# A change to a kernel

A Trainium2 kernel in Tile. Each change is traced through the code before it is run; then its result is given, and at the end why.

## The inputs

From the reference program:

~~~python
D_MODEL = 1024
BATCH = 1
SEQ = 1024
DEPTH = 1
HEAD_DIM = 64
NA_HEADS = 8
NA_WIDTH = NA_HEADS * HEAD_DIM
NA_KH = 8
NA_KW = 16
GRID_W = 64
SWA_Q_HEADS = 8
SWA_KV_HEADS = 2
SWA_WIDTH = SWA_Q_HEADS * HEAD_DIM
SWA_KV_WIDTH = SWA_KV_HEADS * HEAD_DIM
SWA_WINDOW = 128
SWA_BLOCK = 128
ROPE_THETA = 10000.0
MIX_WIDTH = NA_WIDTH + SWA_WIDTH
LN_EPS = 1e-5
MASK_VALUE = -1e30
SECTION_WIDTHS = (NA_WIDTH, NA_WIDTH, NA_WIDTH, NA_WIDTH, SWA_WIDTH, SWA_KV_WIDTH, SWA_KV_WIDTH, SWA_WIDTH)
IN_WIDTH = sum(SECTION_WIDTHS)
SPLIT_POINTS = tuple(sum(SECTION_WIDTHS[:i + 1]) for i in range(len(SECTION_WIDTHS) - 1))
DEEPNORM_ALPHA = (2.0 * DEPTH) ** 0.25
DEEPNORM_BETA = (8.0 * DEPTH) ** -0.25
kernel_name = "hymba_natten_swa_deepnorm_encoder"
_drawn_inputs = setup_inputs
def setup_inputs(seed: int = 0) -> dict:
    key = jax.random.key(seed)
    k_x, k_in, k_rpb, k_sink, k_out, k_g, k_b = jax.random.split(key, 7)
    x = jax.random.normal(k_x, (BATCH, SEQ, D_MODEL), jnp.float32)
    col_scale = jnp.concatenate([
        jnp.ones((2 * NA_WIDTH,), jnp.float32),
        jnp.full((NA_WIDTH,), DEEPNORM_BETA, jnp.float32),
        jnp.ones((NA_WIDTH + SWA_WIDTH + SWA_KV_WIDTH,), jnp.float32),
        jnp.full((SWA_KV_WIDTH,), DEEPNORM_BETA, jnp.float32),
        jnp.ones((SWA_WIDTH,), jnp.float32),
    ])
    w_in = jax.random.normal(k_in, (DEPTH, D_MODEL, IN_WIDTH), jnp.float32) * (D_MODEL ** -0.5) * col_scale
    rel_pos_bias = 0.02 * jax.random.normal(k_rpb, (DEPTH, NA_HEADS, 2 * NA_KH - 1, 2 * NA_KW - 1), jnp.float32)
    sink_logits = 0.5 * jax.random.normal(k_sink, (DEPTH, SWA_Q_HEADS), jnp.float32)
    w_out = jax.random.normal(k_out, (DEPTH, MIX_WIDTH, D_MODEL), jnp.float32) * (MIX_WIDTH ** -0.5) * DEEPNORM_BETA
    ln_gain = 1.0 + 0.02 * jax.random.normal(k_g, (DEPTH, D_MODEL), jnp.float32)
    ln_bias = 0.02 * jax.random.normal(k_b, (DEPTH, D_MODEL), jnp.float32)
    return {"x": x, "w_in": w_in, "rel_pos_bias": rel_pos_bias, "sink_logits": sink_logits,
            "w_out": w_out, "ln_gain": ln_gain, "ln_bias": ln_bias}
def setup_inputs(seed=0):
    import zlib
    import numpy as np
    out = dict(_drawn_inputs(seed))
    spreads = {}
    factors = {'rel_pos_bias': 64.0, 'sink_logits': 64.0, 'ln_gain': 7.316, 'ln_bias': 7.415}
    for name, (base, spread) in spreads.items():
        noise = np.random.default_rng([zlib.crc32(name.encode()), seed]).standard_normal(out[name].shape)
        drawn = base * np.exp(spread * noise) if base else spread * noise
        out[name] = __import__('jax').numpy.asarray(drawn.astype(out[name].dtype))
    for name, factor in factors.items():
        out[name] = (out[name] * factor).astype(out[name].dtype)
    return out
~~~

## The kernel

This version passes the check below. Parts that the changes do not touch are left out, as marked.

~~~python
from contextlib import ExitStack
import concourse.bass as bass
import concourse.tile as tile
from concourse import mybir
from concourse.masks import make_identity
F32 = mybir.dt.float32
F32R = mybir.dt.float32r
F16 = mybir.dt.float16
I32 = mybir.dt.int32
BF16 = mybir.dt.bfloat16
AF = mybir.ActivationFunctionType
ALU = mybir.AluOpType
S = 1024
D = 1024
HD = 64
GW = 64
ROWS = 16
KT = D // 128
ALPHA = 2.0 ** 0.25
EPS = 1e-5
NEG = -1e30
PSCALE = 2.0 ** 14
QSCALE = 2.0 ** -15
LTT, LPP, BP, BH, BR, ND, NA, NX, F1 = 1, 6, 2, 9, 5, 1, 1, 6, 0.2
NSPLIT, NP = 6, 2
ORDER = ["zb0", "z0", "zb1", "kb", "qb0", "z1", "qb1", "zb2", "qb2", "k0", "qb3", "zb3", "q0", "k1", "q1",
         "k2", "q2", "k3", "q3", "z2", "z3"]
NPRO = 6
NS = 21 - NPRO
ZPRO = (0, 1, 2, 5)
ZSUM = (1, 5, 13, 14)
# ... lines 32 to 41 stand in the diff
VA_STEP = [(0, 1, 1), (0, 1, 3), (1, 0, 1), (1, 0, 3)]
WO_TAG = ("wor", "wor", "raw", "raw") + ("wr",) * 5 + ("wor", "wor", "raw", "raw", "raw", "wr", "wr")
M_AT = [105, 112, 118, 120]
WO_PRE = (9, 10, 12, 13, 14, 15)
WO_POST = (7, 8)
WO_MAX = 72
EO = (4, 5, 6, 7, 0, 1, 2, 3)
LAST = ((0, 384), (384, 128))
NPE = 384
PRE_AT = (12, 20)
WO_AT = [80, 84, 88, 92, 128, 129, 130, 131]
WO_LD = [18, 22, 26, 30, 36, 39, 42, 45, 48, 112, 116, 33, 130, 130]
WIN0 = (0, 8, 24, 40)
WINW = (24, 32, 32, 24)
NROW = (11, 12)
NKEY = tuple(12 * w for w in WINW)
BOFF = (0, 23 * WINW[0], 23 * WINW[0], 23 * (WINW[0] + WINW[1]))
BTOT = 23 * (WINW[0] + WINW[1] + WINW[3])
ROPE_PERM = list(range(0, 16)) + list(range(32, 48)) + list(range(16, 32)) + list(range(48, 64))
SWAP = list(range(16, 32)) + list(range(0, 16))
def hybrid_block(ctx, tc, xT, x, wt, wv, wo, bias, sink, gain, lbias, cos, sin, bmask, out):
# ... lines 63 to 69 stand in the diff
    ps2 = ctx.enter_context(tc.tile_pool(name="ps2", bufs=2, space=PS))
    ps1 = ctx.enter_context(tc.tile_pool(name="ps1", bufs=1, space=PS))
    def bank(tag):
        bufs = {"pj": 2, "s": 4, "t": 2}[tag]
        return (ps1 if bufs == 1 else ps2).tile([128, 512], F32, tag=tag, name=f"ps_{tag}", bufs=bufs)
# ... lines 75 to 90 stand in the diff
    identf = const.tile([128, 128], F32, name="identf")
    make_identity(nc, identf)
    vb = zp.tile([128, 8, 2, 2, HD], F16, tag="zv", name="vb", bufs=1)
    vsc = const.tile([128, 1], F32, name="vsc")
    vrs = const.tile([128, 1], F32, name="vrs")
    vscb = const.tile([128, 2], F32, name="vscb")
    invt = const.tile([128, 2], F32, name="invt")
    NT = len(ORDER)
    xsc = const.tile([128, 1], F32, name="xsc")
    xrs = const.tile([128, 1], F32, name="xrs")
    NW = NPRO + 1
    wm = const.tile([128, 2 * NPRO + NS], F32, name="wm")
    wg = const.tile([128, NW], F32, name="wg")
    wsc = const.tile([128, NW], F32, name="wsc")
    inv = const.tile([128, NW], F32, name="inv")
    sg = const.tile([128, 3], F32, name="sg")
    cs = const.tile([128, 4, 128], BF16, name="cs")
    zc = const.tile([128, 4], F32, name="zc")
    zg = const.tile([128, 1], F32, name="zg")
    msc = const.tile([128, 1], F32, name="msc")
    zcol = const.tile([128, 3], F32, name="zcol")
    wom = const.tile([128, 16], F32, name="wom")
    wog = const.tile([128, 1], F32, name="wog")
    wos = const.tile([128, 1], F32, name="wos")
    oinv = const.tile([128, 1], F32, name="oinv")
    rsg = const.tile([128, 1], F32, name="rsg")
    junk = zp.tile([128, 2048], BF16, tag="ze", name="junk", bufs=1)
    ones = const.tile([128, 128], BF16, name="ones")
    bm = const.tile([128, 384], F32, name="bm")
    sk = const.tile([128, 8], F32, name="sk")
    nsk = const.tile([128, 8], F32, name="nsk")
    raws, parts, tiles = {}, {}, {}
    def stk(kind):
        if kind == "q":
            return tiles["kq"].tile([128, S], F16, tag="qs", name="qs", bufs=4)
        return tiles["kq"].tile([128, S], F16, tag="ks", name="ks", bufs=8)
# ... lines 127 to 136 left out
    def enq(eng, fn, *deps, prio=1, after=0):
        op = Op(eng, fn, deps, prio)
        if clock["step"] is not None:
            queues[eng].append(op)
        elif after:
            events.setdefault(ran[0] + after, []).append(op.emit)
# ... lines 143 to 146 left out
    def pop(eng, n, top=1, late=0):
        q = queues[eng]
        ready = [op for op in q if op.prio <= top and all(
            d.step is not None and d.step + d.lag < clock["step"] + late for d in op.deps)]
        ready = sorted(ready, key=lambda op: op.prio)[:n]
        for op in ready:
            q.remove(op)
            op.emit()
        return len(ready)
# ... lines 156 to 163 left out
    def w_load(m):
        if m < NL:
            raw = wp.tile([128, 4, 128], F32, tag="wr", name=f"wr{m}", bufs=5)
            nc.sync.dma_start(raw, wt[m // 2, m % 2])
            raws[m] = raw
    def w_split(m):
        if m >= NH:
            return
        def hi():
            h = wp.tile([128, 4, 128], F16, tag="wh", name=f"wh{m}", bufs=4)
            l = wp.tile([128, 4, 128], F16, tag="wl", name=f"wl{m}", bufs=4)
            parts[m] = (h, l)
            nc.scalar.activation(h, raws[m], AF.Copy, scale=scale)
        def lo():
            h, l = parts[m]
            raw = raws.pop(m)
            nc.gpsimd.tensor_scalar(raw, raw, scale, 1.0, op0=ALU.mult, op1=ALU.mult)
            nc.gpsimd.tensor_sub(l, raw, h)
        g = min(m // 2, NPRO)
        scale = wsc[:, g:g + 1]
        o = enq("act", hi, load_ops.get(("w", m)), prio=0.5)
        o = enq("pool", lo, o, prio=0.5)
        w_ops[m] = o
        if m + 5 < NL:
            load_ops["w", m + 5] = enq("sp", lambda: w_load(m + 5), o)
    w_ops, stk_ops, load_ops = {}, {}, {}
    scrap = wp.tile([128, S], BF16, name="scrap", bufs=1)
# ... lines 191 to 193 left out
    def w_scan(m):
        out = scrap[:, :512]
        if m // 2 in ZPRO:
            zabs.setdefault(m // 2, len(zabs))
            out = z_abs(m // 2)[:, 512 * (m % 2):512 * (m % 2) + 512]
        nc.scalar.activation(out, raws[m].rearrange("p k c -> p (k c)"), AF.Abs, accum_out=wm[:, m:m + 1])
    def z_tree(n):
        if n in zabs:
            a = z_abs(n).rearrange("p (k c) -> p k c", c=128)
            nc.vector.tensor_add(a[:, 0:4], a[:, 0:4], a[:, 4:8])
            nc.vector.tensor_add(a[:, 0:2], a[:, 0:2], a[:, 2:4])
            nc.vector.tensor_add(cs[:, zabs[n] % 4], a[:, 0], a[:, 1])
    def w_scale(n):
        g, v = wg[:, n:n + 1], inv[:, n:n + 1]
        c, m = (2 * n, 2) if n < NPRO else (2 * NPRO, NS)
        ps = bank("t")
        if n in ZPRO:
            m = 128
            nc.tensor.matmul(ps[:, :m], ones, cs[:, zabs[n] % 4], start=True, stop=True)
        else:
            nc.tensor.matmul(ps[:, :m], ones, wm.bitcast(BF16)[:, 2 * c + 1:2 * (c + m):2], start=True, stop=True)
        nc.vector.tensor_reduce(g, ps[:, :m], axis=mybir.AxisListType.X, op=ALU.max if n >= NPRO or n in ZPRO else ALU.add)
        nc.vector.tensor_scalar_max(g, g, 2.0 ** -30)
        nc.vector.tensor_scalar(v.bitcast(I32), g.bitcast(I32), 0x7F800000, None, op0=ALU.bitwise_and)
        nc.vector.tensor_scalar(wsc[:, n:n + 1].bitcast(I32), v.bitcast(I32), 0x7F800000, None, op0=ALU.bitwise_xor)
        nc.vector.tensor_scalar(v, v, xrs, 0.5, op0=ALU.mult, op1=ALU.mult)
        nk, nq = ORDER.index("kb"), ORDER.index("qb0")
        if n >= NPRO - 1:
            i = n - NPRO + 1
            nc.vector.tensor_scalar(vscb[:, i:i + 1], v, vsc, 0.5, op0=ALU.mult, op1=ALU.mult)
            nc.vector.tensor_scalar_mul(invt[:, i:i + 1], v, 0.5)
        if n == NPRO:
            for i, (a, b) in enumerate(((nk, nq), (nk, NPRO), (NPRO, NPRO))):
                nc.vector.tensor_scalar(sg[:, i:i + 1], inv[:, a:a + 1], inv[:, b:b + 1], -0.125 / QSCALE ** 2,
                                        op0=ALU.mult, op1=ALU.mult)
            nc.vector.reciprocal(rsg, sg[:, 2:3])
# ... lines 230 to 234 left out
    def split_hl(h, l, src, scaled, eng):
        def hi():
            if scaled:
                nc.scalar.activation(h(), src, AF.Copy, scale=QSCALE)
            else:
                nc.scalar.copy(h(), src)
        def lo():
            if scaled:
                nc.vector.scalar_tensor_tensor(l(), src, QSCALE, h(), op0=ALU.mult, op1=ALU.subtract)
            else:
                (nc.gpsimd if eng == "pool" else nc.vector).tensor_sub(l(), src, h())
        return hi, lo
    def split_q(p, half, src, dep=None):
        sl = slice(512 * half, 512 * half + 512)
# ... lines 249 to 251 left out
        for j in range(2):
            a, o = slice(64 * j, 64 * j + 64), slice(64 - 64 * j, 128 - 64 * j)
            hi, lo = split_hl(lambda j=j, a=a: own("q", p, j)[a, sl], lambda j=j, o=o: own("q", p, j)[o, sl],
                              src[a], dep is None, eng)
            o1 = enq("act", hi, dep, prio=prio, after=28 if dep else 0)
            ops.append(enq(eng, lo, o1, prio=prio, after=32 if dep else 0))
            stk_ops.setdefault((p, j, half), []).append(ops[-1])
        return ops
    def split_k(p, half, src, dep=None):
        sl = slice(512 * half, 512 * half + 512)
# ... lines 262 to 264 left out
        for j in range(2):
            a, o = slice(64 * j, 64 * j + 64), slice(64 - 64 * j, 128 - 64 * j)
            hi, lo = split_hl(lambda j=j, a=a: own("kh", p, j)[a, sl], lambda j=j, a=a: own("kl", p, j)[a, sl],
                              src[a], dep is None, eng)
# ... lines 269 to 273 left out
            ops.append(o2)
# ... lines 275 to 278 left out
    def rope(ps, half):
        live = clock["step"] is not None
        sl = slice(512 * half, 512 * half + 512)
        eng, mul = ("pool", nc.gpsimd) if live else ("dve", nc.vector)
        raw = tiles["ap"].tile([128, 512], F32, tag="va", name="rp_raw", bufs=6)
        sw = tiles["ap"].tile([128, 512], F32, tag="va", name="rp_sw", bufs=6)
        o1 = enq("act", lambda: nc.scalar.activation(raw, ps, AF.Copy, scale=QSCALE), prio=0)
        o2 = enq("dve", lambda: nc.vector.stream_shuffle(sw, raw, SWAP), o1, after=2)
        o3 = enq(eng, lambda: mul.tensor_mul(raw, raw, tiles["cos"][:, sl]), o2, after=3)
        o4 = enq(eng, lambda: mul.tensor_mul(sw, sw, tiles["sin"][:, sl]), o2, after=3)
        o5 = enq(eng, lambda: mul.tensor_add(raw, raw, sw), o3, o4, after=4)
        return raw, o1, o5
    def evac(name, half, ps):
        sl = slice(512 * half, 512 * half + 512)
# ... lines 293 to 295 left out
        if kind in ("kb", "qb"):
            raw, o1, o5 = rope(ps, half)
            if kind == "kb":
                split_k("b", half, raw, o5)
            else:
                split_q(f"b{p}", half, raw, o5)
# ... lines 302 to 309 left out
        if name in ORDER[:3]:
            nc.scalar.activation(zt[e][:, sl], ps, AF.Silu, scale=inv[:, n:n + 1])
            return []
        half_inv = invt[:, 0:1] if n < NPRO else invt[:, 1:2]
        o = enq("act", lambda: nc.scalar.activation(zt[e][:, sl], ps, AF.Tanh, scale=half_inv), prio=0)
        o2 = enq("dve", lambda: nc.vector.scalar_tensor_tensor(
            zt[e][:, sl], zt[e][:, sl], 1.0, ps, op0=ALU.add, op1=ALU.mult), o, prio=0)
        stk_ops.setdefault(name, []).append(o2)
# ... lines 318 to 322 left out
    def new_group():
        if len(groups) >= 2:
            need(*groups[-2])
        return bank("pj")
    def project(name):
        n = ORDER.index(name)
        w_split(2 * n + 2)
        for half in range(2):
            ps = new_group()
            for k in range(KT):
# ... lines 333 to 335 left out
                if n + 2 < NPRO and half == 0 and k == 4:
                    w_scan(2 * n + 4)
                if n + 2 < NPRO and half == 1 and k == 0:
                    w_scan(2 * n + 5)
                if half == 0 and k == 4:
                    w_split(2 * n + 3)
                if n + 2 < NPRO and half == 1 and k == 3:
                    z_tree(n + 2)
                if n + 2 < NPRO and half == 1 and k == 7:
                    w_scale(n + 2)
                for i, (a, b) in enumerate(((h, x16h), (h, x16l), (l, x16h))):
# ... lines 347 to 349 left out
                    nc.tensor.matmul(ps, a[:, k % 4, :], mv,
                                     start=(k == 0 and i == 0), stop=(k == KT - 1 and i == 2))
                    if not (k == KT - 1 and i == 2):
                        yield
            groups.append(evac(name, half, ps))
            yield
    fill = []
    def run_to(c):
        while ran[0] < c:
            pump(1)
            ran[0] += 1
            for fn in events.pop(ran[0], ()):
                fn()
    def pump(n):
        while n > 0 and fill:
            try:
                next(fill[0])
                n -= 1
            except StopIteration:
                fill.pop(0)
    WO_SEQ = [(e, a) for a in range(2) for e in EO[:4]] + [(e, a) for e in EO[4:] for a in range(2)]
    wo_raw = {}
    def wo_scan(n):
        nc.scalar.activation(scrap[:, :512], wo_raw[n], AF.Abs, accum_out=wom[:, n:n + 1])
    ordered = ExitStack()
    with ExitStack() as vctx:
        vp = vctx.enter_context(tc.tile_pool(name="vp", bufs=2))
        vw = vctx.enter_context(tc.tile_pool(name="vw", bufs=1))
        wvh, wvl = [], []
        warm = vp.tile([128, 128], F16, name="warm", bufs=1)
        nc.vector.memset(warm, 0.0)
        ps = bank("t")
# ... lines 382 to 405 stand in the diff
                nc.scalar.copy(h[:, a:b], raw[:, a:b])
                yield
            for a, b in zip(cuts, cuts[1:]):
                nc.vector.tensor_sub(l[:, a:b], raw[:, a:b], h[:, a:b].bitcast(F32))
                yield
        def interleave(*gens):
# ... lines 412 to 534 stand in the diff
            ps = bank("s")
            nc.tensor.transpose(ps[:, :128], vg.to_broadcast([128, 128]), identf)
            nc.vector.tensor_reduce(vg, ps[:, :128], axis=AXX, op=ALU.max)
            nc.vector.tensor_scalar_max(vg, vg, 2.0 ** -60)
            nc.vector.tensor_scalar(vsc.bitcast(I32), vg.bitcast(I32), 0x7F800000, None, op0=ALU.bitwise_and)
            nc.vector.tensor_scalar_mul(vsc, vsc, 2.0 ** -14)
            nc.vector.reciprocal(vrs, vsc)
            nc.vector.tensor_scalar_mul(vsc, vsc, 1.0 / PSCALE)
        vts = {}
        def v_part(t):
            if t > 0:
                vt, v3 = vts.pop(t - 1)
                nc.vector.scalar_tensor_tensor(vt[:, :, 1, :], v3, vrs, vt[:, :, 0, :], op0=ALU.mult, op1=ALU.subtract)
                nc.vector.tensor_copy(vb[:, t - 1], vt[:, 8:10])
                nc.sync.dma_start(
# ... lines 550 to 556 stand in the diff
        sums = {}
        def sum_load(j):
            if j < NS:
                i = SUMS[j]
                sums[i] = big_tile(f"ws{i}", (128, 2, 4, 128), F32)
                nc.sync.dma_start(sums[i], wt[NPRO + i].rearrange("h p k c -> p h k c"))
        zps = {}
        def z_sum(n):
            zps[n] = bank("t")
            nc.tensor.matmul(zps[n][:, :128], ones, cs[:, zabs[n] % 4], start=True, stop=True)
        def z_max(n):
            j = ZSUM.index(n - NPRO)
            nc.vector.tensor_reduce(zc[:, j:j + 1], zps.pop(n)[:, :128], axis=AXX, op=ALU.max)
        def sum_w(j):
            i = SUMS[j]
            t, c = sums[i].rearrange("p h k c -> p (h k c)"), 2 * NPRO + i
            if i >= NS - NR:
                for h in range(2):
                    raws[2 * (NPRO + i) + h] = sums[i][:, h]
            if i in DSUM:
                nc.vector.tensor_reduce(wm[:, c:c + 1], t, axis=AXX, op=ALU.add, apply_absolute_value=True)
            elif i in ZSUM:
                n = NPRO + i
                zabs[n] = len(zabs)
                nc.scalar.activation(z_abs(n), t, AF.Abs, accum_out=wm[:, c:c + 1])
                if i == ZSUM[-1]:
                    at(ran[0] + 70, z_tree, n)
                else:
                    for d, fn in ((23, z_tree), (47, z_sum), (51, z_max)):
                        at(ran[0] + d, fn, n)
            else:
                nc.scalar.activation(scrap, t, AF.Abs, accum_out=wm[:, c:c + 1])
            sum_load(j + 4)
        def at(c, fn, *a):
            events.setdefault(c, []).append(lambda: fn(*a))
        def m_scale(i):
# ... lines 593 to 595 left out
            elif i == 1:
                z_max(n)
                nc.vector.tensor_reduce(zg, zc, axis=AXX, op=ALU.max)
            elif i in (2, 3):
                for n in ZPRO[2 * i - 4:2 * i - 2]:
                    nc.vector.tensor_max(zg, zg, wg[:, n:n + 1])
            elif i == 4:
                nc.vector.tensor_scalar_max(zg, zg, 2.0 ** -30)
                nc.vector.tensor_mul(zg, zg, gm)
            elif i == 5:
                nc.vector.tensor_mul(zg, zg, vg)
                nc.vector.tensor_scalar_mul(zg, zg, 2.0 ** 13 / 60000.0)
            elif i == 6:
                nc.vector.reciprocal(msc, zg)
                nc.vector.tensor_mul(zcol[:, 0:1], vsc, msc)
            elif i == 7:
# ... lines 612 to 619 left out
        def wo_pre(i):
            wo_scan(WO_PRE[i])
            wo_raw.pop(WO_PRE[i])
# ... lines 623 to 632 left out
        for i in range(NS):
            at(14 + 14 * i, sum_w, i)
        at(219, w_scale, NPRO)
        fill.extend(project(n) for n in ORDER[:NPRO])
        run_to(100)
    rawp = ctx.enter_context(tc.tile_pool(name="rawp", bufs=3, reuse_waits="tile"))
    actx = ExitStack()
    tiles["kq"] = actx.enter_context(tc.tile_pool(name="kq", bufs=4, reuse_waits="tile"))
    ap = actx.enter_context(tc.tile_pool(name="ap", bufs=3, reuse_waits="tile"))
# ... lines 642 to 647 left out
    def gather_v(p, b):
        w = WINW[b]
        t = ap.tile([128, 4, 256], F16, tag="va", name=f"va{p}_{b}", bufs=6)
# ... lines 651 to 653 left out
    def unit_list():
        us = []
        for p in range(4):
            for j in range(2):
                for i in range(8):
                    us.append(("b", p, j, i, i % 2 == 1))
        for p in range(4):
            for j in range(2):
                for b in range(4):
                    for half in range(2):
                        us.append(("a", p, j, (b, half), half == 1))
        return us
    units = unit_list()
    split = [ap.tile([128, 3, 2, 128], F16, name=f"split{i}", bufs=1) for i in range(NSPLIT)]
# ... lines 668 to 682 left out
    def stage_load(u, i):
        g, p, j, t, _ = u
        n, _c = geom(u)
        if g == "a":
            b, half = t
            if half == 0 and b != 2:
# ... lines 689 to 695 left out
                op = enq("pool", lambda: nc.gpsimd.tensor_scalar(bv, bv, rsg, -1.0, op0=ALU.mult, op1=ALU.mult),
# ... lines 697 to 700 left out
    def stage_qk(u):
        g, p, j, t, _ = u
        n, _c = geom(u)
        ps = bank("s")
        m, end = n, 384
        if g == "a":
# ... lines 707 to 711 left out
            bias_t, op = st.pop((u, "b"))
            need(op)
            init = 3e38
        else:
# ... lines 716 to 721 left out
            init = nsk[:, h:h + 1]
# ... lines 723 to 726 left out
        if g == "b" and t < 2:
            nc.vector.tensor_copy(s0[:, 384:385], nsk[:, h:h + 1])
        elif units.index(u) == 64:
# ... lines 730 to 732 left out
        nc.vector.tensor_tensor_reduce(sn[:, :m], ps[:, :m], bias_t, sg[:, c:c + 1], init,
                                       op0=ALU.add, op1=ALU.min, accum_out=nm)
# ... lines 735 to 737 left out
    def stage_exp(u):
        n, _c = geom(u)
        m = n + 1 if u[0] == "b" else n
        sn, nm = st.pop((u, "sn")), st.pop((u, "nm"))
        pt = st.pop((u, "ps"))
# ... lines 743 to 747 left out
        nc.scalar.activation(pt[:, :m], sn[:, :m], AF.Exp, bias=nm, scale=-1.0, accum_out=sm[:, k:k + 1])
        st[u, "p"] = pt
    def stage_tr(u):
        g, p, j, t, _ = u
        n, ch = geom(u)
        pt = st.pop((u, "p"))
        c, m = ch[0], len(ch)
        hl = split[units.index(u) % NSPLIT]
        src = pt[:, :n].rearrange("p (k c) -> p k c", c=c)
        nc.scalar.activation(hl[:, :m, 0, :c], src, AF.Copy, scale=PSCALE)
        nc.vector.scalar_tensor_tensor(hl[:, :m, 1, :c], src, PSCALE, hl[:, :m, 0, :c],
                                       op0=ALU.mult, op1=ALU.subtract)
        tr = ap.tile([128, 6, 128], F16, tag="tr", name="tr", bufs=BH)
# ... lines 761 to 765 left out
    def stage_pv(q):
        ps = st[q, "o"] = bank("t")
        for m in range(4):
# ... lines 769 to 771 left out
            tr = st.pop((u, "tr"))
# ... lines 773 to 782 left out
            for i, (a, b_) in enumerate(mms):
                nc.tensor.matmul(ps[:, HD * m:HD * m + HD], a, b_, start=(i == 0), stop=(i == len(mms) - 1))
    def stage_on(q):
        g, p, j, h = quad(q)
        ps = st.pop((q, "o"))
        ri = ap.tile([128, 4], F32, tag="ri", name="ri", bufs=4)
        nc.vector.reciprocal(ri, st.pop((q, "sm")))
        if j == 0:
            on[g, p, h] = ap.tile([128, 4, 2, HD], F32, tag="on", name="on", bufs=2)
        nc.vector.tensor_mul(on[g, p, h][:, :, j, :], ps[:, :4 * HD].rearrange("p (m e) -> p m e", e=HD),
                             ri.unsqueeze(2).to_broadcast([128, 4, HD]))
    def stage_ot(q):
# ... lines 795 to 798 left out
        ps = bank("t")
        o = on.pop((g, p, h))
        for i in range(4):
            nc.tensor.transpose(ps[:, 128 * i:128 * i + 128], o[:, i].rearrange("p h e -> p (h e)"), identf)
        if g == "b":
            z = zt[4 + p][:, 512 * h:512 * h + 512]
            nc.vector.scalar_tensor_tensor(z, ps, z_col(4 + p), z, op0=ALU.mult, op1=ALU.mult)
        else:
            for i in range(2):
                b = 2 * h + i
                z = zt[p].rearrange("p (r c) -> p r c", c=GW)[:, :, 16 * b:16 * b + 16]
                src = ps[:, 256 * i:256 * i + 256].rearrange("p (r c) -> p r c", c=16)
                nc.vector.scalar_tensor_tensor(z, src, z_col(p), z, op0=ALU.mult, op1=ALU.mult)
# ... lines 812 to 817 left out
    def pump_to(u):
        n = 0
        for k, c in enumerate(FILL_N):
# ... lines 821 to 825 left out
    def m_alloc(e, pool):
        if pool is big:
            t = big_tile(f"m{e}", (128, 2, S), F16)
        else:
            t = pool.tile([128, 2, S], F16, tag="m", name=f"m{e}", bufs=4)
# ... lines 831 to 835 left out
    def wo_max():
        nc.vector.tensor_reduce(wog, wom, axis=mybir.AxisListType.X, op=ALU.max)
    def wo_turn():
        ps = bank("t")
        nc.tensor.transpose(ps[:, :128], wog.to_broadcast([128, 128]), identf)
        wo_parts["max"] = ps
    def wo_scale(i):
        if i == 0:
            nc.vector.tensor_reduce(wog, wo_parts.pop("max")[:, :128], axis=mybir.AxisListType.X, op=ALU.max)
            nc.vector.tensor_scalar_max(wog, wog, 2.0 ** -30)
        elif i == 1:
            nc.vector.tensor_scalar(wog.bitcast(I32), wog.bitcast(I32), 0x7F800000, None, op0=ALU.bitwise_and)
            nc.vector.reciprocal(wos, wog)
        else:
            nc.vector.tensor_scalar_mul(wos, wos, 2.0 ** 14)
            nc.vector.tensor_scalar(oinv, zg, wog, 2.0 ** -14 / ALPHA, op0=ALU.mult, op1=ALU.mult)
    def wo_load(n):
        if n < 16:
            tag = WO_TAG[n]
            pool, bufs = (rawp, 3) if tag == "raw" else (wp, {"wr": 5, "wor": 2}[tag])
            raw = pool.tile([128, 512], F32, tag=tag, name=f"wor{n}", bufs=bufs)
            e, a = WO_SEQ[n]
            nc.sync.dma_start(raw, wo[e, :, 512 * a:512 * a + 512])
            wo_raw[n] = raw
    wo_ops = {}
    def wo_split(n):
        def hi():
            if n < 8:
                if n % 2 == 0:
                    wo_pair[0] = big_tile(f"wo{n}", (128, 2, 2, 512), F16)
                t = wo_pair[0][:, n % 2]
            else:
                t = tiles["fp"].tile([128, 2, 512], F16, tag="wo", name=f"wo{n}", bufs=8)
            wo_parts[n] = [t[:, 0, :], t[:, 1, :]]
            if 8 <= n < 14:
                nc.scalar.copy(wo_parts[n][0], wo_raw[n])
            else:
                nc.scalar.activation(wo_parts[n][0], wo_raw[n], AF.Copy, scale=wos)
        def lo():
            h, l = wo_parts[n]
            raw = wo_raw.pop(n)
            if 8 <= n < 14:
                (nc.vector if q == "dve" else nc.gpsimd).tensor_sub(l, raw, h)
            elif q == "dve":
                nc.vector.scalar_tensor_tensor(l, raw, wos, h, op0=ALU.mult, op1=ALU.subtract)
            else:
                nc.gpsimd.tensor_scalar(raw, raw, wos, 1.0, op0=ALU.mult, op1=ALU.mult)
                nc.gpsimd.tensor_sub(l, raw, h)
# ... lines 884 to 890 left out
    def m_queue(e):
        m_alloc(e, big)
        m_ops[e] = []
        for h in (slice(0, 512), slice(512, S)):
            o = enq("act", lambda h=h: nc.scalar.copy(mh[e][:, h], zt[e][:, h]))
            m_ops[e].append(enq("pool", lambda h=h: nc.gpsimd.tensor_sub(
# ... lines 897 to 901 left out
    def out_mms(t, a, ps, es, c=None):
        o, w = (0, 512) if c is None else LAST[c]
        ts, cs = slice(128 * t, 128 * t + 128), slice(o, o + w)
        ps = ps[:, o:o + w]
        for e in es:
# ... lines 907 to 910 left out
            for i, (lh, rh) in enumerate(((mh[e], woh), (mh[e], wol), (ml[e], woh))):
                nc.tensor.matmul(ps, lh[:, ts], rh[:, cs],
# ... lines 913 to 915 left out
    def out_head(ts, es, tag):
        for t in ts:
            if tag == "pj":
                obank[t, 0] = new_group()
                groups.append([])
            elif tag is not None:
                obank[t, 0] = bank(tag)
        for e in es:
            for t in ts:
                yield from out_mms(t, 0, obank[t, 0], [e])
    def final():
        actx.close()
        fp = ctx.enter_context(tc.tile_pool(name="fp", bufs=2, reuse_waits="tile"))
# ... lines 929 to 933 left out
        for n in range(8, 14):
            nc.gpsimd.tensor_scalar(wo_raw[n], wo_raw[n], wos, 1.0, op0=ALU.mult, op1=ALU.mult)
        for e in EO[4:]:
            m_split(e, slice(0, 512), nc.scalar.copy, nc.vector.tensor_sub)
            for n in (WO_SEQ.index((e, 0)), WO_SEQ.index((e, 1))):
                wo_split(n)
        for e in EO[4:]:
            m_split(e, slice(512, S), nc.scalar.copy, nc.vector.tensor_sub)
        gb, bb = gain_tile[0], zslot("bb")
        nc.sync.dma_start(bb, lbias.partition_broadcast(128))
        xrs, stats = {}, {}
        def x_load(t):
            if t < 8:
                xrs[t] = fp.tile([128, D], F32, tag="xr", name="xr", bufs=NX)
                nc.sync.dma_start(xrs[t], x[t])
        def residual(t, a, ps, c=None):
# ... lines 950 to 954 left out
            for n, o, w in pieces:
                xv = xrs[t][:, 512 * a + o:512 * a + o + w]
                nc.vector.scalar_tensor_tensor(xv, ps[:, o:o + w], oinv, xv, op0=ALU.mult, op1=ALU.add)
                nc.vector.bn_stats(stats[t][:, n, :], xv)
        def row_stats(t):
# ... lines 960 to 962 left out
            nc.scalar.activation(sd, mv[:, 1:2], AF.Sqrt, bias=eps, scale=ALPHA ** 2)
# ... lines 964 to 971 left out
        def norm_last(t):
            ts = slice(128 * t, 128 * t + 128)
            xr = xrs[t]
# ... lines 975 to 991 left out
        def norm(t):
            ts = slice(128 * t, 128 * t + 128)
            xr = xrs[t]
# ... lines 995 to 1028 left out
        ps = bank(next(tags))
# ... lines 1030 to 1151 left out
    for half in range(2):
# ... lines 1153 to 1177 left out
def kernel(**inputs):
# ... lines 1179 to 1183 left out
    for name in _NAMES:
        a = host[name]
        arrays[f"in_{name}"] = a
        args.append(nc.dram_tensor(f"in_{name}", a.shape, mybir.dt.from_np(a.dtype), kind="ExternalInput").ap())
# ... lines 1188 to 1192 left out
~~~

## The check

Each version is built for the chip and then run in the instruction-level simulator with its race detector on. The run must end, and the outputs must be finite and agree with the reference within bounds. A version can fail by a data race, a semaphore race, a deadlock, NaN or inf, wrong values, a read of memory that it has not written, or a refusal by the build. The simulator fills memory that was never written with NaN and refuses most reads of bytes that still belong to an earlier tile. Tile gives a tile its slot at its first write; tiles of one tag take their slots in the order in which the code first writes them, while other ready work may be reordered; a deadlock over slots is found when the kernel is built. The race detector takes semaphore waits and drains, with what follows from them, as order. Queue order serves between TensorE's matmuls and transposes, except in the row-tile case below; on another engine it does not order a compute instruction's write after an earlier compute instruction's read, whatever the distance. It also counts as data races, when nothing orders them, two engines on one PSUM bank and 32-partition quadrant, reads included; two matmuls from different row tiles of one tiling mode into one bank and quadrant; and two Pool instructions in which different Q7 cores both read or both write the same 16 partitions, the cores being counted from each operand's start partition. A wait on an engine's compute instruction covers its earlier compute instructions. Most reads of SBUF or PSUM bytes last written under another tensor's name are refused, padding included.

## Change 1, to the kernel above

~~~diff
--- before.py
+++ after.py
@@ -32,10 +32,11 @@
 DSUM = (4, 7)
 SUMS = list(range(11)) + [13, 11, 14, 12]
 NR = 8
+SCALE_AT = ((5, 4), (7, 0))
 FILL = ORDER[NPRO:]
 FILL_AT = [0, 8, 17, 25, 33, 41, 49, 57, 66, 74.5, 82.5, 91, 99, 107, 114, 121.5, 124, 126, 128, 131, 136]
 ZTAG = {"z3": "zv", "zb3": "zc", "z2": "zs", "zb1": "zd", "zb2": "ze"}
-X1AT = 4
+X2POOL = (1, 3, 5)
 Z3_END = 119
 WIN_AT = [186, 202, 218, 234]
 VA_AT = [46, 49, 52, 55]
@@ -63,7 +64,7 @@
     nc = tc.nc
     PS = bass.MemoryType.PSUM
     const = ctx.enter_context(tc.tile_pool(name="const", bufs=1))
-    big = ctx.enter_context(tc.tile_pool(name="big", bufs=8))
+    big = ctx.enter_context(tc.tile_pool(name="big", bufs=4))
     wp = ctx.enter_context(tc.tile_pool(name="wp", bufs=3))
     zp = ctx.enter_context(tc.tile_pool(name="zp", bufs=1))
     dram = ctx.enter_context(tc.tile_pool(name="dram", bufs=1, space=bass.MemoryType.DRAM))
@@ -75,16 +76,18 @@
     vd = dram.tile([4, S, 256], F16, name="vd")
     vwin = [dram.tile([4, ROWS, WINW[b] * 256], F16, name=f"vwin{b}") for b in range(4)]
     taken = [0]
-    def big_tile(name, shape=(128, 2, 512), dt=F32R):
+    def big_tile(name, shape, dt):
         n = taken[0]
         taken[0] += 1
-        tag = "big" if n < 8 or 16 <= n < 24 or n >= 32 + NS else "big2"
-        return big.tile(list(shape), dt, tag=tag, name=name)
-    xh, xl, x16h, x16l = {}, {}, {}, {}
-    for half in range(2):
-        for k in range(KT):
-            t = big_tile(f"x{half}{k}")
-            xh[half, k], xl[half, k] = t[:, 0, :], t[:, 1, :]
+        return big.tile(list(shape), dt, tag="xb" if n % 8 < 4 else "xc", name=name)
+    xh, xl, x1, x1pair, x16h, x16l = {}, {}, {}, [], {}, {}
+    for k in range(KT):
+        t = big.tile([128, 2, 512], F32R, tag="xa" if k < 4 else "xb", name=f"x0{k}")
+        xh[k], xl[k] = t[:, 0, :], t[:, 1, :]
+    for k in range(0, KT, 2):
+        t = big.tile([128, 2, 512], F32, tag="xc", name=f"x1{k}")
+        x1[k], x1[k + 1] = t[:, 0, :], t[:, 1, :]
+        x1pair.append(t.rearrange("p i c -> p (i c)"))
     zt = {}
     def zslot(name, tag="z"):
         return zp.tile([128, S], F32, tag=tag, name=name, bufs=3 if tag == "z" else 1)
@@ -382,24 +385,27 @@
         for _ in range(27):
             nc.tensor.matmul(ps[:, :128], warm, warm, start=True, stop=True)
         nc.vector.memset(ones, 2.0 ** -13)
-        def load_x(half, k, cuts=(0, 512)):
+        def load_x(k, cuts=(0, 512)):
             raw = vp.tile([128, 512], F32, tag="xr", name="xraw", bufs=4)
             for q, a, b in zip((nc.scalar, nc.sync) if len(cuts) == 3 else (nc.sync,), cuts, cuts[1:]):
-                q.dma_start(raw[:, a:b], xT[half, k, :, a:b])
+                q.dma_start(raw[:, a:b], xT[0, k, :, a:b])
                 yield
             for a, b in zip(cuts, cuts[1:]):
-                (nc.scalar.copy if len(cuts) == 2 else nc.vector.tensor_copy)(xh[half, k][:, a:b], raw[:, a:b])
+                (nc.scalar.copy if len(cuts) == 2 else nc.vector.tensor_copy)(xh[k][:, a:b], raw[:, a:b])
                 yield
             for a, b in zip(cuts, cuts[1:]):
-                nc.vector.tensor_sub(xl[half, k][:, a:b], raw[:, a:b], xh[half, k][:, a:b].bitcast(F32))
+                nc.vector.tensor_sub(xl[k][:, a:b], raw[:, a:b], xh[k][:, a:b].bitcast(F32))
                 yield
+        wvr = []
+        wvm = vw.tile([128, KT], F32, name="wvm")
         def load_wv(k, cuts=(0, 640)):
-            raw = vp.tile([128, 640], F32, tag="wvr", name="wvraw", bufs=3)
+            raw = vp.tile([128, 640], F32, tag="wvr", name="wvraw", bufs=8)
+            wvr.append(raw)
             for q, a, b in zip((nc.sync, nc.scalar), cuts, cuts[1:]):
                 q.dma_start(raw[:, a:b], wv[k, :, a:b])
                 yield
-            h = vw.tile([128, 640], F32R, name=f"wvh{k}")
-            l = vw.tile([128, 640], F32R, name=f"wvl{k}")
+            h = vw.tile([128, 640], F32R, tag=f"vh{k}", name=f"wvh{k}")
+            l = vw.tile([128, 640], F32R, tag=f"vl{k}", name=f"wvl{k}")
             wvh.append(h)
             wvl.append(l)
             for a, b in zip(cuts, cuts[1:]):
@@ -412,123 +418,191 @@
             gens = list(gens)
             while gens:
                 gens = [g for g in gens if next(g, g) is not g]
-        def v_mms(ps, t, a, k, passes=(0, 1, 2)):
-            ts = slice(128 * (t % 4), 128 * (t % 4) + 128)
-            cs = slice(320 * a, 320 * a + 320)
-            for i in passes:
-                lh, rh = ((xh, wvh), (xl, wvh), (xh, wvl))[i]
-                nc.tensor.matmul(ps[:, :320], lh[t // 4, k][:, ts], rh[k][:, cs],
-                                 start=(k == 0 and i == 0), stop=(k == KT - 1 and i == 2))
         AXX = mybir.AxisListType.X
-        xm = const.tile([128, 16], F32, name="xm")
         gm = const.tile([128, 1], F32, name="gm")
-        def x_max(half, k):
-            i = 8 * half + k
-            nc.vector.tensor_reduce(xm[:, i:i + 1], xh[half, k].bitcast(F32), axis=AXX, op=ALU.max,
-                                    apply_absolute_value=True)
-        staged = [0]
-        def stage(name):
-            tag = ("xr", "xr", "xr", "xr", "wvr", "wvr", "wvr", "vt", "vt", "vt")[staged[0] % 10]
-            staged[0] += 1
-            if tag == "xr":
-                return vp.tile([128, 512], F32, tag="xr", name=name, bufs=4)
-            return vp.tile([128, 640], F32, tag=tag, name=name, bufs=3)[:, :512]
-        def x_scale():
-            ps = bank("t")
-            nc.tensor.transpose(ps[:, :128], gm.to_broadcast([128, 128]), identf)
-            nc.vector.tensor_reduce(gm, ps[:, :128], axis=AXX, op=ALU.max)
+        vo = const.tile([128, 1], F32, name="vo")
+        wvs = const.tile([128, 1], F32, name="wvs")
+        wv16h, wv16l = {}, {}
+        def wv_scan(k):
+            nc.scalar.activation(scrap[:, :640], wvr[k], AF.Abs, accum_out=wvm[:, k:k + 1])
+        xm = const.tile([128, 12], F32, name="xm")
+        def x_max(i, src):
+            nc.vector.tensor_reduce(xm[:, i:i + 1], src, axis=AXX, op=ALU.max, apply_absolute_value=True)
+        def wv_scale(ps):
+            nc.tensor.matmul(ps[:, 320:328], ones, wvm.bitcast(BF16)[:, 1:2 * KT:2], start=False, stop=True,
+                             skip_group_check=True)
+            nc.vector.tensor_reduce(vo, ps[:, 320:328], axis=AXX, op=ALU.max)
+            nc.vector.tensor_scalar_max(vo, vo, 2.0 ** -30)
+            nc.vector.tensor_scalar(vo.bitcast(I32), vo.bitcast(I32), 0x7F800000, None, op0=ALU.bitwise_and)
+            nc.vector.tensor_scalar(wvs.bitcast(I32), vo.bitcast(I32), 0x7F800000, None, op0=ALU.bitwise_xor)
+        def wv_hi(k):
+            tag = f"vl{k}" if k < 6 else f"vx{k}"
+            t = vw.tile([128, 2, 640], F16, tag=tag, name=f"wf{k}")
+            wv16h[k], wv16l[k] = t[:, 0, :], t[:, 1, :]
+            nc.scalar.activation(wv16h[k], wvr[k], AF.Copy, scale=wvs)
+        def wv_lo(k):
+            nc.vector.scalar_tensor_tensor(wv16l[k], wvr[k], wvs, wv16h[k], op0=ALU.mult, op1=ALU.subtract)
+        def x_turn(ps):
+            nc.tensor.matmul(ps[:, 320:448], gm.to_broadcast([128, 128]), identf, start=False, stop=True,
+                             skip_group_check=True)
+        def x_scale(ps):
+            nc.vector.tensor_reduce(gm, ps[:, 320:448], axis=AXX, op=ALU.max)
             nc.vector.tensor_scalar_max(gm, gm, 2.0 ** -16)
             nc.vector.tensor_scalar(xrs.bitcast(I32), gm.bitcast(I32), 0x7F800000, None, op0=ALU.bitwise_and)
             nc.vector.tensor_scalar_mul(xrs, xrs, 2.0 ** -14)
             nc.vector.reciprocal(xsc, xrs)
-        x2raw = {}
-        x2 = [(h, k) for h in range(2) for k in range(KT)]
-        def x2_load(j):
-            if j < len(x2):
-                x2raw[j] = stage("xraw2")
-                nc.sync.dma_start(x2raw[j], xT[x2[j]])
-        def x16_part(j):
-            half, k = x2[j]
-            raw = x2raw.pop(j)
+        def x16_alloc(half, k):
             if k % 2 == 0:
-                t = big_tile(f"xf{half}{k}", (128, 2, 2, 512), F16)
+                t = big.tile([128, 2, 2, 512], F16, tag="xd" if half else "xa", name=f"xf{half}{k}")
                 for i in range(2):
                     x16h[half, k + i], x16l[half, k + i] = t[:, i, 0, :], t[:, i, 1, :]
-            h, l = x16h[half, k], x16l[half, k]
-            nc.scalar.activation(h, raw, AF.Copy, scale=xsc)
-            if k in (1, 3) or (half, k) == (0, 5):
+        def x1_hi(k):
+            if k < 6:
+                nc.scalar.activation(x16h[1, k], x1[k], AF.Copy, scale=xsc)
+            else:
+                nc.vector.tensor_scalar_mul(x16h[1, k], x1[k], xsc)
+        def x1_lo(k):
+            nc.vector.scalar_tensor_tensor(x16l[1, k], x1[k], xsc, x16h[1, k], op0=ALU.mult, op1=ALU.subtract)
+        x2raw = {}
+        def x2_load(k):
+            if k < 4:
+                x2raw[k] = vp.tile([128, 512], F32, tag="xr", name="xraw2", bufs=4)
+            else:
+                x2raw[k] = vp.tile([128, 640], F32, tag="wvr", name="xraw2", bufs=8)[:, :512]
+            nc.sync.dma_start(x2raw[k], xT[0, k])
+        def x2_hi(k):
+            x16_alloc(0, k)
+            nc.scalar.activation(x16h[0, k], x2raw[k], AF.Copy, scale=xsc)
+        def x2_lo(k):
+            raw, h, l = x2raw.pop(k), x16h[0, k], x16l[0, k]
+            if k in X2POOL:
                 nc.gpsimd.tensor_scalar(raw, raw, xsc, 1.0, op0=ALU.mult, op1=ALU.mult)
                 nc.gpsimd.tensor_sub(l, raw, h)
             else:
                 nc.vector.scalar_tensor_tensor(l, raw, xsc, h, op0=ALU.mult, op1=ALU.subtract)
-        v32 = [vw.tile([128, 640], F32, name=f"v32_{t}") for t in range(8)]
+        v32 = {}
         vm = vw.tile([128, 8], F32, name="vm")
         def v_out(ps, t, a):
+            if t not in v32:
+                v32[t] = vw.tile([128, 640], F32, tag=f"vh{t}", name=f"v32_{t}")
             cs = slice(320 * a, 320 * a + 320)
-            nc.scalar.copy(v32[t][:, cs], ps[:, :320])
+            if t < 4:
+                nc.scalar.copy(v32[t][:, cs], ps[:, :320])
+            else:
+                nc.scalar.activation(v32[t][:, cs], ps[:, :320], AF.Copy, scale=vo)
         def v_max(t):
             nc.vector.tensor_reduce(vm[:, t:t + 1], v32[t], axis=AXX, op=ALU.max, apply_absolute_value=True)
-        tags = ("pj", "pj", "s", "s", "t", "t", "s", "s")
-        banks = [bank(t) for t in tags]
+        ROT = ("pj", "s", "t", "s")
+        banks = {(t, a): bank(ROT[t]) for a in range(2) for t in range(4)}
         ordered.enter_context(tc.manual_schedule())
-        first = load_wv(0, (0, 320, 640)), load_x(0, 0, (0, 256, 512))
+        first = load_wv(0, (0, 320, 640)), load_x(0, (0, 256, 512))
         for i in (0, 1, 1):
             next(first[i])
         interleave(*first)
-        interleave(load_wv(1), load_x(0, 1))
+        wv_scan(0)
+        def ahead(k):
+            interleave(load_wv(k), load_x(k))
+            wv_scan(k)
+            if k > 1:
+                x_max(k - 2, xh[k - 2].bitcast(F32))
+        ahead(1)
         for k in range(KT):
             if k + 2 < KT:
-                interleave(load_wv(k + 2), load_x(0, k + 2))
-            if k >= X1AT:
-                interleave(load_x(1, 2 * (k - X1AT)))
-                interleave(load_x(1, 2 * (k - X1AT) + 1))
-                x_max(0, k - X1AT)
+                ahead(k + 2)
+            elif k + 2 == KT:
+                for j in range(KT):
+                    nc.sync.dma_start(x1[j], xT[1, j])
+                for j in (6, 7):
+                    x_max(j, xh[j].bitcast(F32))
+                x_max(8, x1pair[0])
             for ps in ([0], [1], [2]) if k == 0 else ([0, 1, 2],):
-                for a in range(2):
-                    for t in range(4):
-                        v_mms(banks[2 * t + a], t, a, k, ps)
+                for g in range(8):
+                    a, t = divmod(g, 4)
+                    for i in ps:
+                        lh, rh = ((xh, wvh), (xl, wvh), (xh, wvl))[i]
+                        nc.tensor.matmul(banks[t, a][:, :320], lh[k][:, 128 * t:128 * t + 128],
+                                         rh[k][:, 320 * a:320 * a + 320],
+                                         start=(k == 0 and i == 0), stop=(k == KT - 1 and i == 2))
+                    if (k, g) == SCALE_AT[0]:
+                        wv_scale(banks[t, a])
+                        for j in range(KT):
+                            wv_hi(j)
+                        for j in range(1, 4):
+                            x_max(8 + j, x1pair[j])
+                        nc.vector.tensor_reduce(gm, xm, axis=AXX, op=ALU.max)
+                    if (k, g) == SCALE_AT[1]:
+                        x_turn(banks[t, a])
+                        x_scale(banks[t, a])
+                        nc.vector.tensor_scalar(vo, vo, xrs, 0.5, op0=ALU.mult, op1=ALU.mult)
         for m in range(5):
             w_load(m)
-        for j in range(10):
-            x2_load(j)
+        for k in range(4):
+            x2_load(k)
         nc.sync.dma_start(bm, bmask)
         nc.sync.dma_start(sk, sink)
         for nm, src, tag in (("cos", cos, "zc"), ("sin", sin, "zs")):
             tiles[nm] = zslot(nm, tag)
             nc.sync.dma_start(tiles[nm], src)
-        for i in range(8):
-            v_out(banks[i], i // 2, i % 2)
+        for k in range(KT):
+            x16_alloc(1, k)
+        x1_hi(6)
+        x1_hi(7)
+        for k in range(KT):
+            wv_lo(k)
+        x1_hi(0)
+        v_out(banks[0, 0], 0, 0)
+        v_out(banks[1, 0], 1, 0)
+        x1_hi(1)
+        v_out(banks[2, 0], 2, 0)
+        v_out(banks[3, 0], 3, 0)
+        for k in range(2, 6):
+            x1_hi(k)
+        for t in range(4):
+            v_out(banks[t, 1], t, 1)
+        for k in range(KT):
+            x1_lo(k)
         for k in range(4, KT):
-            x_max(0, k)
+            x2_load(k)
+        for m in range(4):
+            w_scan(m)
+        for n in range(2):
+            z_tree(n)
         for k in range(KT):
-            x_max(1, k)
-        nc.vector.tensor_reduce(gm, xm, axis=AXX, op=ALU.max)
-        for i in range(8):
-            if i in (0, 1):
-                w_scan(2 * i)
-                w_scan(2 * i + 1)
-            if i == 5:
-                nc.vector.tensor_scalar_mul(nsk, sk, -1.0)
-            ps = bank(tags[i])
+            x2_hi(k)
+        for k in X2POOL:
+            x2_lo(k)
+        def v16(ps, t, a, k, i):
+            lh, rh = ((x16h, wv16h), (x16h, wv16l), (x16l, wv16h))[i]
+            nc.tensor.matmul(ps[:, :320], lh[1, k][:, 128 * t:128 * t + 128], rh[k][:, 320 * a:320 * a + 320],
+                             start=(k == 0 and i == 0), stop=(k == KT - 1 and i == (2 if a == 0 else 2)))
+        set_a = [bank(r) for r in ROT]
+        for i in range(3):
             for k in range(KT):
-                v_mms(ps, 4 + i // 2, i % 2, k)
-                if i == 1 and k == 2:
-                    x_scale()
-                if i in (1, 2) and k == 4:
-                    z_tree(i - 1)
-                if i in (2, 3) and k == 4:
-                    w_scale(i - 2)
-            if 1 <= i < 5:
-                for j in range(4 * (i - 1), 4 * (i - 1) + 4):
-                    x16_part(j)
-                    x2_load(j + 10)
-            v_out(ps, 4 + i // 2, i % 2)
-            if i >= 3:
-                v_max(i - 3)
-            if i in (3, 4):
-                w_split(i - 3)
-        for t in range(5, 8):
-            v_max(t)
+                for t in range(4):
+                    v16(set_a[t], t, 0, k, i)
+        for t in range(4):
+            v_out(set_a[t], 4 + t, 0)
+        for k in (0, 2):
+            x2_lo(k)
+        set_b = [bank(r) for r in ROT]
+        for n, t in enumerate((2, 0, 1, 3)):
+            for k in range(KT):
+                for i in range(3):
+                    v16(set_b[t], t, 1, k, i)
+                if (n, k) == (0, 6):
+                    w_scale(0)
+                    w_split(0)
+                    w_split(1)
+                    x2_lo(4)
+                    x2_lo(6)
+                    x2_lo(7)
+                if (n, k) == (1, 5):
+                    w_scale(1)
+                    nc.vector.tensor_scalar_mul(nsk, sk, -1.0)
+                    for j in range(4):
+                        v_max(j)
+            v_out(set_b[t], 4 + t, 1)
+            v_max(4 + t)
         vg = const.tile([128, 1], F32, name="vg")
         def v_scale():
             nc.vector.tensor_reduce(vg, vm, axis=AXX, op=ALU.max)
@@ -550,7 +624,7 @@
                     vd[:, 128 * (t - 1):128 * t, :].rearrange("q p e -> p q e"),
                     vt[:, 0:8].rearrange("p (q h) i e -> p q (h i e)", h=2))
             if t < 8:
-                vt = vp.tile([128, 10, 2, HD], F16, tag=("vt", "wvr")[t % 2], name=f"vt{t}", bufs=3)
+                vt = vp.tile([128, 10, 2, HD], F16, tag="wvr", name=f"vt{t}", bufs=8)
                 v3 = v32[t].rearrange("p (h e) -> p h e", e=HD)
                 nc.scalar.activation(vt[:, :, 0, :], v3, AF.Copy, scale=vrs)
                 vts[t] = vt, v3
~~~

### Trace

1. The hunks in order.
- Constants: `SCALE_AT = ((5, 4), (7, 0))` and `X2POOL` come in, `X1AT` goes.
- `big` has bufs=4, with tags xa, xb, xc, xd in place of big and big2. `x1` pairs sit on xc as F32 [128,2,512].
- `load_x` loses its half argument. `load_wv` keeps its raws in `wvr` (tag wvr, bufs 8) and puts its splits on tags vh{k}, vl{k}.
- New: `wv_scan`, `wv_scale`, `wv_hi`, `wv_lo`, `x_turn`, `x_scale`, `x1_*`, `x2_*`. `xm` shrinks to 12 columns, `v32` moves onto the vh tags, and `wf{k}` goes on vl{k} or vx{k}.
- The first V loop covers token tiles 0 to 3 in f32r and issues the scaling work at `SCALE_AT`. Tiles 4 to 7 are then done in F16.
- `vt` moves to tag wvr, bufs 8.

2. Space. Four tags of four 4096-byte slots make 65536 bytes, as did two tags of eight. In `vw`, the old 24 tiles of 2560 bytes (8 wvh, 8 wvl, 8 v32) become 18 (8 vh, 8 vl, 2 vx). In `vp`, eight wvr slots replace three wvr and three vt, which adds 5120 bytes against 15360 saved. The sum falls, so no refusal comes from here.

3. First slots of `big`. x0 k=0..3 take xa and k=4..7 take xb; four x1 pairs take xc. Each tag has exactly four tiles, so all sixteen fit. `x16_alloc(1, k)` takes four xd, and `x16_alloc(0, k)` takes xa only in `x2_hi`, after the f32r loop has last read xh[0..3]. This closes.

4. Is the extra matmul into an open bank sound? `wv_scale(banks[t, a])` at g=4 gives a=1, t=0. It writes columns 320:328 with `start=False`. The bank's k=0, i=0 matmul had `start=True`, which by the Trainium skill's PSUM page clears the written-bits over the whole 2 KiB bank on every quadrant that it writes. Columns 320 and up were not written since, so the bits are clear and the matmul overwrites. The running sums in columns 0:320 are untouched. `x_turn` on columns 320:448 of banks[0,0] follows the same rule. For the DVE read beside later PE writes, the bank is one tile, so the dependency is tracked. No fault in the bits.

5. What does `wv_scale` read? It reads `wvm`, eight columns, one per `wv_scan(k)`. `ahead(1)` and the scan of 0 come before the loop. Inside it, `if k + 2 < KT: ahead(k + 2)` runs for k=0..5, so `ahead(7)` is issued at the top of k=5. By (5,4) all eight columns have been written in program order, and `wvr` holds eight raws. The reduction to `vo` and the xor into `wvs` follow on DVE. This is complete.

6. What do the other statements at (5,4) read? The block goes on:
`for j in range(1, 4): x_max(8 + j, x1pair[j])`
`nc.vector.tensor_reduce(gm, xm, axis=AXX, op=ALU.max)`
Who writes `x1pair[1..3]`? The only writer is `nc.sync.dma_start(x1[j], xT[1, j])`, under `elif k + 2 == KT`, which means k=6. Run by hand:
- k=0: `ahead(2)`, which issues x_max(0).
- k=3: `ahead(5)`, x_max(3).
- k=5: `ahead(7)`, x_max(5); then g=0..4; then at g=4 `wv_scale`, `wv_hi(0..7)`, `x_max(9)`, `x_max(10)`, `x_max(11)`, and the reduction of `xm`.
- k=6: the eight x1 DMAs, x_max(6), x_max(7), x_max(8).
So three DVE reductions read x1 tiles one trip before any write to them. A dependency tracker orders accesses by the program, so it makes the later DMA wait for the read; it does not make the read wait for the later DMA.

7. Could another write fill those bytes first? The xc tag has only the four x1 pairs before this point, and each pair is allocated without a fill. No memset or DMA under these names precedes k=6. The tile has not even had its first write, which is when it gets its slot. Question closed against the code: the read has no source.

8. The `gm` reduction reads all twelve columns of `xm`. At (5,4) columns 0..5 are written and 9..11 come from the bad reads. Columns 6, 7 and 8 are written only at k=6. So even without step 6, this read meets three never-written columns.

9. A second consequence of k=5: `wv_hi(5)` is issued after g=4 and allocates `wf5` on tag vl5, while `wvl[5]` is still read by the g=5, 6, 7 matmuls of k=5 (`lh, rh = (xh, wvl)` for i=2). The new tile's first write must wait for those matmuls, which stand later in the code. If issue follows program order strictly, that could be a slot cycle at the build. If ACT merely waits while PE runs on, those three groups need only operands already loaded (xh[5], wvh[5], wvl[5]) and no cycle forms. Which of the two holds under `manual_schedule` is not on the printed lines. For k<5, the vl readers are already past.

10. Remaining places, briefly. `wf6` and `wf7` use fresh vx tags, so wvl[6] and wvl[7] survive. `v32[t]` on vh{t} comes after the loop has read wvh. `x2_load(4..7)` takes wvr slots after `wv_lo` has read the raws. In the F16 part, `vo` holds the power-of-two product with xrs and 0.5; since `ones`-style factors of the inverse by xor give 2/v, the 0.5 is accounted for. `x2_lo` runs for 1, 3, 5, then 0, 2, then 4, 6, 7: each once.

11. Weighing. Steps 6 and 8 are certain on every schedule: x1 tiles and xm columns are read before anything has written them. Step 9 could appear as a build deadlock but depends on unseen scheduling. A build-time complaint about a tile without a first write would be the same fault. NaN on the way would only follow from the unwritten read. The forecast is a failure by a read of never-written memory, first met at `x_max(9, x1pair[1])`.

Verdict before the run: it reads memory that it has not written, or goes out of bounds (chance of passing: 3 in 100).

### Result

The version read memory that it had not written, or went out of bounds.

~~~text
RuntimeError: Attempt to read data for sbuf tensor x12_89 (id: 15) accessed memory that's uninitialized
~~~

## Trying a fix

Steps 6 and 8 found this. The message's `x12` is `x1{k}` at k=2, hence `x1pair[1]`, read by `x_max(9, ...)`; `_89` is likely a suffix. `SCALE_AT` sets it off. Trip 6 supplies the data, columns 6 to 8 and step 9's finished `wvl[5]` readers.

~~~diff
--- before.py
+++ after.py
@@ -33,5 +33,5 @@
 SUMS = list(range(11)) + [13, 11, 14, 12]
 NR = 8
-SCALE_AT = ((5, 4), (7, 0))
+SCALE_AT = ((6, 4), (7, 0))
 FILL = ORDER[NPRO:]
 FILL_AT = [0, 8, 17, 25, 33, 41, 49, 57, 66, 74.5, 82.5, 91, 99, 107, 114, 121.5, 124, 126, 128, 131, 136]
~~~

At (6, 4) the eight x1 loads and `x_max` 6, 7 and 8 stand earlier in the code, so all twelve columns are written before `gm`. The readers of `wvl[0]` to `wvl[5]` are past, and `wf6` and `wf7` have their own tags. The work at (7, 0) still follows. The risk is a second fault in the F16 part or in the left-out lines that the early stop hid; nothing printed shows one. Chance of passing: 90 in 100.

The patched version passed the check.

The pass confirms that placing the block at (6, 4) cures the fault; the patched version was not run on a chip. The patch also places `wv_scale` and `wv_hi`, which did not read the unwritten tiles, eight matmul groups later. By the code, moving only `x_max` 9 to 11 and the `gm` reduction to (6, 4) would also remove the unwritten reads; no run tested it.

## Why change 1 failed

Most reads need an earlier write of the same bytes; the rule comes from the check, the order from the code. Before the change, the `xm` reduction stood after the whole k loop and after every `x_max`, so loads and columns preceded it. A chip would take whatever bytes stood there into `gm`, hence into `xrs` and `xsc`. A large stale value would raise `gm` and cost the F16 splits precision; a small one would leave the x1 tiles and columns 6 to 8 out of the maximum (inferred, not run).

The trace in hindsight. The forecast of the failure was right, and by the real cause: step 6 decided it, with the access that step 11 named. Step 8 holds as well in its three never-written columns.

Step 3 is false in "Each tag has exactly four tiles": that holds of the first tiles alone, sixteen with the four on xd. Then `x16_alloc(0, k)` puts four more on xa, and `big_tile` puts more on xb and xc. Step 1 is false in listing `x_scale`, and with `x2_*` also `x2_load`, as new: both stood in the old code and are rewritten. Step 9's list of operands leaves out `xl[5]`, which the same matmuls read; `ahead(5)` wrote it at k=3. The verdict rested on none of these.

Step 9's open doubt of a slot cycle over `wf5` on vl5 is answered by the failing run itself. A deadlock over slots is found at the build, and that version was built and then stopped at a read in the simulator, so no such cycle formed.

To carry over. When a read is moved to an earlier place in the code, list each tile and column that it reads and check that a write of each still stands before it. In an unrolled loop, a load or partial result under a guard may be written only in a later trip.
